# A change to a kernel

A Trainium2 kernel in Tile. Each change is traced through the code before it is run; then its result is given, and at the end why.

## The inputs

From the reference program:

~~~python
D_MODEL = 1024
BATCH = 1
SEQ = 512
DEPTH = 1
D_MIX = D_MODEL
D_A = D_MIX // 2
D_B = D_MIX - D_A
N_HEADS_A = 8
HEAD_DIM_A = D_A // N_HEADS_A
N_GROUPS_B = 8
GROUP_DIM_B = D_B // N_GROUPS_B
CHUNK = 128
CONV_WIDTH = 31
D_IN = 2 * D_A + 2 * D_B
D_FF = -(-8 * D_MODEL // (3 * 256)) * 256
N_MOD = 6
EPS = 1e-6
DEPTH_2 = 2
HEAD_DIM = 64
FOX_HEADS = 8
NSA_HEADS = 8
NSA_KV_GROUPS = 2
NSA_GROUP_SIZE = NSA_HEADS // NSA_KV_GROUPS
CMP_BLOCK = 32
CMP_STRIDE = 16
SLC_BLOCK = 64
N_SELECT = 16
WINDOW = 512
Q_BLOCK = 128
POOL_WINDOWS = (2, 4, 8, 16)
POOL_GROUP = D_MODEL // len(POOL_WINDOWS)
FFN_HIDDEN = -(-8 * D_MODEL // (3 * 256)) * 256
RMS_EPS = 1e-6
NEG_INF = -1e30
BIG = 1e30
N_EVEN = (DEPTH_2 + 1) // 2
N_ODD = DEPTH_2 // 2
MIX_WIDTH = (FOX_HEADS + NSA_HEADS) * HEAD_DIM
KV_DIM = NSA_KV_GROUPS * HEAD_DIM
IN_COLS = sum(IN_SIZES)
_drawn_inputs = setup_inputs
def setup_inputs(seed=0):
    out = dict(first_inputs(seed))
    for name, value in second_inputs(seed + 1).items():
        if name != "x":
            out[name + "_2"] = value
    return out
def setup_inputs(seed=0):
    import zlib
    import numpy as np
    out = dict(_drawn_inputs(seed))
    spreads = {}
    factors = {'b_in': 4.644, 'a_ln_g': 4.483, 'a_ln_b': 8.0, 'b_conv_b': 4.27, 'b_gn_b': 6.684}
    for name, (base, spread) in spreads.items():
        noise = np.random.default_rng([zlib.crc32(name.encode()), seed]).standard_normal(out[name].shape)
        drawn = base * np.exp(spread * noise) if base else spread * noise
        out[name] = __import__('jax').numpy.asarray(drawn.astype(out[name].dtype))
    for name, factor in factors.items():
        out[name] = (out[name] * factor).astype(out[name].dtype)
    return out
~~~

## The kernel

This version passes the check below. Parts that the changes do not touch are left out, as marked.

~~~python
from collections import deque
from contextlib import ExitStack, nullcontext
from functools import partial
import concourse.bass as bass
import concourse.tile as tile
from concourse import mybir
from concourse._compat import with_exitstack
F32 = mybir.dt.float32
F32R = mybir.dt.float32r
AF = mybir.ActivationFunctionType
OP = mybir.AluOpType
AX = mybir.AxisListType
PSUM = bass.MemoryType.PSUM
P = 128
S = 512
D = 1024
KD = 8
FF = 2816
KF = 22
KF0 = 14
HS = 256
EPS = 1e-6
HALVES = ((0, 256), (256, 512))
FULL = ((0, 512),)
NB = 41
class Ordered:
    def __init__(self, tc, eng):
        self.tc, self.eng, self.on = tc, eng, False
    def __getattr__(self, name):
        f = getattr(self.eng, name)
        def g(*a, **k):
            ins = f(*a, **k)
            if self.on:
                self.tc.keep_in_program_order(ins)
            return ins
        return g
@with_exitstack
def body(ctx: ExitStack, tc: tile.TileContext, I: dict, out, dbg=None):
    nc = tc.nc
    cp = ctx.enter_context(tc.tile_pool(name="cp", bufs=1))
    ar = ctx.enter_context(tc.tile_pool(name="ar", bufs=NB))
    tp = ctx.enter_context(tc.tile_pool(name="tp", bufs=1))
    ps = ctx.enter_context(tc.tile_pool(name="ps", bufs=1, space=PSUM))
    V, G, SC, TE = (Ordered(tc, e) for e in (nc.vector, nc.gpsimd, nc.scalar, nc.tensor))
    def ordered(on):
        V.on = SC.on = TE.on = on
    def A(name, dt=F32):
        return ar.tile([P, 2, S], dt, tag="m", name=name)
    def T(name="t"):
        return tp.tile([P, S], F32, tag="t", name=name, bufs=4)
    def SQ():
        return tp.tile([P, S], F32, tag="sq", name="sq", bufs=3)
    def ACC():
        return tp.tile([P, S], F32, tag="acc", name="acc", bufs=3)
    def small(w, name):
        return tp.tile([P, w], F32, tag=f"sm{w}", name=name, bufs=6)
    def MM():
        return ps.tile([P, S], F32, tag="mm", name="mm", bufs=4)
    def ST():
        return ps.tile([P, S], F32, tag="st", name="st", bufs=2)
    def AXP():
        return ps.tile([P, S], F32, tag="ax", name="ax", bufs=2)
    def act(o, i, f=AF.Identity, **kw):
        return SC.activation(o, i, f, **kw)
    def stt(o, a, s, b, op0, op1):
        return V.scalar_tensor_tensor(o, a, s, b, op0=op0, op1=op1)
    def tt(o, a, b, op):
        return V.tensor_tensor(o, a, b, op=op)
    def ts(o, a, s, op, s2=None, op2=None):
        if op2 is None:
            return V.tensor_scalar(o, a, s, None, op0=op)
        return V.tensor_scalar(o, a, s, s2, op0=op, op1=op2)
    def dump(name, tiles):
        if dbg is not None and name in dbg:
            for k, t in enumerate(tiles):
                nc.sync.dma_start(dbg[name][:, k, :], t)
    ident = cp.tile([P, P], F32, name="ident")
    ones = cp.tile([P, P], F32, name="ones")
    epsc = cp.tile([P, 1], F32, name="epsc")
    V.memset(ones, 1.0)
    V.memset(epsc, EPS)
    G.affine_select(ident, ones, pattern=[[-1, P]], compare_op=OP.is_equal, fill=0.0, base=0, channel_multiplier=1)
    vecs = {}
    def flat(apx):
        n = len(apx.shape)
        letters = "abcde"[:n]
        return apx.rearrange(f"{' '.join(letters)} -> ({' '.join(letters)})") if n > 1 else apx
    def load_vecs(gi, grp):
# ... lines 89 to 93 left out
        def turn():
            pt = ST()
            TE.transpose(pt[:, :r0], rt[:r0, :P], ident[:r0, :r0])
            col = cp.tile([P, r0], F32, name=f"col{gi}")
            V.tensor_copy(col, pt[:, :r0])
            c0 = 0
            for name, src, n in grp:
                vecs[name] = col[:, c0:c0 + n]
                c0 += n
        return turn
# ... lines 104 to 112 left out
    def ada_load(w, c0):
        sl = []
        for ch in range(2):
            for b in range(2):
                a = A("adaw").rearrange("p a c -> p (a c)").rearrange("p (k m) -> p k m", k=4)
                cs = slice(c0 + ch * HS, c0 + (ch + 1) * HS)
                nc.sync.dma_start(a, w[b * S:(b + 1) * S, cs].rearrange("(k p) m -> p k m", p=P))
                sl.append(a)
        return sl
    cact = cp.tile([P, KD], F32, name="cact")
    c32 = cp.tile([P, KD, 32], F32, name="c32")
    mod = cp.tile([P, 64], F32, name="mod")
    def ada_pair(sl, col, bias, bank=MM):
        pq = bank()
        for ch in range(2):
            for b in range(2):
                for j in range(4):
                    yield TE.matmul(pq[32 * j:32 * j + 32, ch * HS:(ch + 1) * HS], lhsT=c32[:, 4 * b + j, :], rhs=sl[2 * ch + b][:, j, :],
                                    start=(b == 0), stop=(b == 1))
        sb = T("adasb")
        act(sb, pq, AF.Copy)
        pt = ST()
        for j in range(4):
            yield TE.transpose(pt[:, j * P:(j + 1) * P], sb[:, j * P:(j + 1) * P], ident)
        rd = small(4, "rd")
        V.tensor_reduce(rd, pt.rearrange("p (j q r) -> p j q r", j=4, q=4)[:, :, :, 0], axis=AX.X, op=OP.add)
        tt(mod[:, col:col + 4], rd, bias, OP.add)
    X = cp.tile([P, KD, S], F32, name="X")
    class Weights:
        def __init__(self, look):
            self.look = look
            self.specs, self.loaded, self.ready, self.done = [], [], [], 0
            self.pool = False
        def plan(self, parts, kt, ncols):
            self.specs.append((parts, kt, ncols, self.pool))
        def load(self):
            parts, kt, ncols, pool = self.specs[self.done]
            n = kt * ncols
            def fl(t):
                return t.rearrange("p a c -> p (a c)")[:, :n]
            def v(t):
                return fl(t).rearrange("p (k m) -> p k m", k=kt)
# ... lines 155 to 159 left out
            def split():
                wh = A("wh", F32R)
                wl = A("wl", F32R)
                act(fl(wh), fl(raw), AF.Copy)
                (G if pool else V).tensor_tensor(fl(wl), fl(raw), fl(wh).bitcast(F32), op=OP.subtract)
                self.ready.append((v(wh), v(wl), kt))
            self.loaded.append(split)
        def _emit(self):
            if not self.loaded:
                self.load()
            self.loaded.pop(0)()
        def ahead(self, n):
            while (self.done < len(self.specs) or self.loaded) and len(self.ready) < n:
                self._emit()
        def take(self):
            r = self.take_()
            self.ahead(self.look)
            return r
        def take_(self):
            self.ahead(1)
            return self.ready.pop(0)
    W = Weights(3)
    W.pool = True
    def rows_of(w, k0, kt, c0, n):
        return w[k0 * P:(k0 + kt) * P, c0:c0 + n].rearrange("(k p) m -> p k m", p=P)
    def plan_cols(w, k0, kt, c0, n):
        W.plan([(0, P, 0, n, rows_of(w, k0, kt, c0, n))], kt, n)
# ... lines 187 to 195 left out
    for k0 in (0, 4):
        for g in range(4):
            plan_cols(I["w_out"][0], k0, 4, g * HS, HS)
    W.pool = False
    def plan_ffn(gate, up, down, pool=False):
        def gu(m):
            plan_cols(gate, 0, 8, m * P, P)
            plan_cols(up, 0, 8, m * P, P)
        def dn(m, k0, kts):
            for kt in kts:
                plan_cols(down, k0, kt, m * P, P)
                k0 += kt
# ... lines 208 to 215 left out
        for m in range(KD):
            dn(m, KF0, (8,))
    plan_ffn(I["w_ffn_in"][0][:, :FF], I["w_ffn_in"][0][:, FF:], I["w_ffn_out"][0], True)
    awi = I["attn_w_in_2"][0]
    FQ, FK, FV, FFG, NQ, KC, VC, KS, VS, KW, VW, NG = 0, 512, 1024, 1536, 1544, 2056, 2184, 2312, 2440, 2568, 2696, 2824
# ... lines 221 to 246 left out
    def wk(slabs):
        for wh, wl, kt in slabs:
            for k in range(kt):
                yield wh[:, k], wl[:, k]
    def drain(it):
        deque(it, maxlen=0)
    class Opd:
        def __init__(self, n, name, lazy=False):
            self.t = [None if lazy else A(name, F32R) for _ in range(n)]
        def mm3s(self, o, k, wh, wl, c0, c1, start, stop):
            hh, hl = self.t[k][:, 0, c0:c1], self.t[k][:, 1, c0:c1]
            yield TE.matmul(o, lhsT=wh, rhs=hh, start=start, stop=False)
            yield TE.matmul(o, lhsT=wh, rhs=hl, start=False, stop=False)
            yield TE.matmul(o, lhsT=wl, rhs=hh, start=False, stop=stop)
        def mm3(self, *a):
            drain(self.mm3s(*a))
        def put(self, k, t, c0, c1, shift=None, scale=None, eng=V):
            hh, hl = self.t[k][:, 0, c0:c1], self.t[k][:, 1, c0:c1]
            if scale is not None:
                act(hh, t, AF.Copy, scale=scale)
                stt(hl, t, scale, hh.bitcast(F32), OP.mult, OP.subtract)
            elif shift is not None:
                act(hh, t, AF.Identity, bias=shift)
                stt(hl, t, shift, hh.bitcast(F32), OP.add, OP.subtract)
            else:
                act(hh, t, AF.Copy)
                eng.tensor_tensor(hl, t, hh.bitcast(F32), op=OP.subtract)
        def tok(self, k, i):
            return self.t[k][:, 0, i * P:(i + 1) * P], self.t[k][:, 1, i * P:(i + 1) * P]
    def mm_tile(o, op, slabs, c0, c1, k0=0):
        lst = list(wk(slabs))
        for k, (wh, wl) in enumerate(lst):
            op.mm3(o, k0 + k, wh, wl, c0, c1, k == 0, k == len(lst) - 1)
    def mm_tok(o, op, slabs, i):
        lst = list(wk(slabs))
        for k, (wh, wl) in enumerate(lst):
            th, tl = op.tok(k, i)
            TE.matmul(o, lhsT=th, rhs=wh, start=(k == 0), stop=False)
            TE.matmul(o, lhsT=tl, rhs=wh, start=False, stop=False)
            TE.matmul(o, lhsT=th, rhs=wl, start=False, stop=(k == len(lst) - 1))
    def rstd(acc, c0, c1, d):
        nt = (c1 - c0) // P
        pst = ST()
        for i in range(nt):
            TE.matmul(pst[:, i:i + 1], lhsT=acc[:, c0 + i * P:c0 + (i + 1) * P], rhs=ones[:, 0:1], start=True, stop=True)
        sd = small(4, "sd")
        act(sd[:, :nt], pst[:, :nt], AF.Sqrt, scale=1.0 / d, bias=epsc)
        rs = small(4, "rs")
        V.reciprocal(rs[:, :nt], sd[:, :nt])
        return rs
    def spread(rs, n):
        psb = ST()
        for i in range(n // P):
            TE.matmul(psb[:, i * P:(i + 1) * P], lhsT=rs[:, i:i + 1].to_broadcast([P, P]), rhs=ident, start=True, stop=True)
        return psb[:, :n]
    def stats(acc, c0, c1, d):
        return spread(rstd(acc, c0, c1, d), c1 - c0)
    def acc_sq(acc, first, src, c0, c1, **kw):
        if first:
            act(acc[:, c0:c1], src, AF.Square, **kw)
        else:
            q = SQ()
            act(q[:, c0:c1], src, AF.Square, **kw)
            tt(acc[:, c0:c1], acc[:, c0:c1], q[:, c0:c1], OP.add)
    def normed(hx, acc, c0, c1, g, shift):
        psb = stats(acc, c0, c1, D)
        for k in range(KD):
            t = T()
            stt(t[:, :c1 - c0], X[:, k, c0:c1], g[:, k:k + 1], psb, OP.mult, OP.mult)
            hx.put(k, t[:, :c1 - c0], c0, c1, None if shift is None else shift[:, k:k + 1])
    adaw = [None] * 4
    W.load()
    W.load()
    for p in (0, 2):
        adaw[p] = ada_load(ada, S * p)
    W.load()
    W.load()
    for p in (1, 3):
        adaw[p] = ada_load(ada, S * p)
    turn_2 = load_vecs(2, [("cw", I["b_conv_w"], 124)])
    turn_3 = load_vecs(3, [("norm2", I["norm2_g"], 8), ("normf", I["norm_f_g"], 8), ("conv_b", I["b_conv_b"], 4), ("gn_g", I["b_gn_g"], 4),
                           ("gn_b", I["b_gn_b"], 4), ("ona", I["out_norm_a_g"], 4), ("onb", I["out_norm_b_g"], 4), ("lng", I["a_ln_g"], 4),
                           ("lnb", I["a_ln_b"], 4), ("psc", I["pool_scale_2"], 8), ("adafb", I["ada_f_b"], 16), ("pe", I["nsa_cmp_pe_2"], 32)])
    ordered(True)
    turn_c()
    act(cact, vecs["c"], AF.Silu)
    V.tensor_copy(c32, cact.unsqueeze(2).to_broadcast([P, KD, 32]))
    acc = ACC()
    pend = None
    for k in range(KD):
        pt = AXP()
        for i in range(4):
            TE.transpose(pt[:, i * P:(i + 1) * P], xt[i][:, k // 4, (k % 4) * P:(k % 4 + 1) * P], ident)
        V.tensor_copy(X[:, k, :], pt)
        if pend is not None:
            tt(acc, acc, pend, OP.add)
        if k == 0:
            act(acc, X[:, k, :], AF.Square)
        else:
            pend = SQ()
            act(pend, X[:, k, :], AF.Square)
    tt(acc, acc, pend, OP.add)
    W.ahead(2)
    turn_1()
    adab = vecs["adab"]
    p0, p2 = ada_pair(adaw[0], 0, adab[:, 0:4], AXP), ada_pair(adaw[2], 8, adab[:, 8:12], AXP)
    for _ in range(16):
        next(p0)
    rs = rstd(acc, 0, S, D)
    for _ in range(8):
        next(p2)
    rsx = ACC()
    act(rsx, spread(rs, S), AF.Copy)
    for _ in range(8):
        next(p2)
    drain(p0)
    drain(p2)
    g1 = cp.tile([P, KD], F32, name="g1")
    hx = Opd(KD, "h")
    def front(q):
        ks = slice(4 * q, 4 * q + 4)
        stt(g1[:, ks], mod[:, 8 + 4 * q:12 + 4 * q], 1.0, vecs["norm1"][:, ks], OP.add, OP.mult)
        ts_ = {}
        for k in range(4 * q, 4 * q + 5):
            if k < 4 * q + 4:
                t = ts_[k] = T()
                stt(t, X[:, k], g1[:, k:k + 1], rsx, OP.mult, OP.mult)
                act(hx.t[k][:, 0], t, AF.Identity, bias=mod[:, k:k + 1])
            if k > 4 * q:
                stt(hx.t[k - 1][:, 1], ts_[k - 1], mod[:, k - 1:k], hx.t[k - 1][:, 0].bitcast(F32), OP.add, OP.subtract)
    front(0)
    bg = deque()
    def pump(n):
        for _ in range(min(n, len(bg))):
            bg.popleft()()
    adaq = deque([(ada, S * p, 4 * p, ("adab", 4 * p)) for p in (4, 5, 6, 7, 8, 9, 10, 11)] +
                 [(I["ada_f_w"], S * p, 48 + 4 * p, ("adafb", 4 * p)) for p in range(4)])
    adal = deque()
    def ada_next(load):
        if load and adaq:
            w, c0, col, b = adaq.popleft()
            adal.append((ada_load(w, c0), col, b))
        elif not load and adal:
            sl, col, (bn, b0) = adal.popleft()
            drain(ada_pair(sl, col, vecs[bn][:, b0:b0 + 4]))
    blk = cp.tile([P, P], F32, name="blk")
    G.memset(blk, 0.0)
    for e in range(2):
        G.memset(blk[64 * e:64 * e + 64, 64 * e:64 * e + 64], 1.0 / 64)
    accB = ACC()
    cv = [A("cv"), A("cv")]
    yb = [cv[c // 2][:, c % 2] for c in range(4)]
    gl = [A("glu"), A("glu")]
    glu = [gl[c // 2][:, c % 2] for c in range(4)]
    last_tap = []
    def conv(cs, c0, c1):
        a = {}
        n = c1 - c0
        nt = n // P
        per = S // n
        banks = {}
        def first(c):
            b, o = divmod(cs.index(c), per)
            if o == 0:
                banks[b] = AXP()
            a[c] = banks[b][:, o * n:(o + 1) * n]
            with tc.issue_after(last_tap[-1]) if last_tap else nullcontext():
                ts(a[c], glu[c][:, c0:c1], cw[:, 30, c:c + 1], OP.mult, vecs["conv_b"][:, c:c + 1], OP.add)
        def tap(c, lag):
            b = max(c0, lag)
            ins = stt(a[c][:, b - c0:], glu[c][:, b - lag:c1 - lag], cw[:, 30 - lag, c:c + 1], a[c][:, b - c0:], OP.mult, OP.add)
            if lag == 30:
                last_tap.append(ins.ins)
        v = cv[cs[0] // 2][:, :, c0:c1]
        def wide(t):
            return t.rearrange("p (x t) -> p x t", x=per)
        zs = [(x0, v[:, x0:x0 + per], []) for x0 in range(0, len(cs), per)]
        def center():
            for x0, vx, z in zs:
                V.tensor_copy(vx, wide(banks[x0 // per]))
                pm = ST()
                for x in range(per):
                    TE.matmul(pm[:, x * n:(x + 1) * n], lhsT=blk, rhs=vx[:, x], start=True, stop=True)
                z.append(T("z"))
                tt(wide(z[0]), vx, wide(pm), OP.subtract)
        def scaled():
            pst = ST()
            for x0, vx, z in zs:
                q = SQ()
                act(q, z[0], AF.Square)
                for j in range(4):
                    TE.matmul(pst[:, 2 * (4 * x0 // per + j):2 * (4 * x0 // per + j) + 2], lhsT=q[:, j * P:(j + 1) * P],
                              rhs=blk.rearrange("p (e x) -> p e x", e=2)[:, :, 0], start=True, stop=True)
            m = 8 * len(zs)
            sd, rs = small(16, "sd16"), small(16, "rs16")
            act(sd[:, :m], pst[:, :m], AF.Sqrt, bias=epsc)
            V.reciprocal(rs[:, :m], sd[:, :m])
            for x0, vx, z in zs:
                pb = ST()
                for j in range(4):
                    for e in range(2):
                        r = 2 * (4 * x0 // per + j) + e
                        TE.matmul(pb[64 * e:64 * e + 64, j * P:(j + 1) * P], lhsT=rs[:, r:r + 1].to_broadcast([P, 64]), rhs=ident,
                                  start=True, stop=True)
                tt(z[0], z[0], pb, OP.mult)
        def closing():
            for x0, vx, z in zs:
                for x in range(per):
                    c = cs[x0 + x]
                    act(vx[:, x], wide(z[0])[:, x], AF.Silu, scale=vecs["gn_g"][:, c:c + 1], bias=vecs["gn_b"][:, c:c + 1])
                if per == 1:
                    acc_sq(accB, x0 == 0, vx[:, 0], c0, c1)
                else:
                    q = SQ()
                    act(wide(q), vx, AF.Square)
                    for x in range(per):
                        tt(accB[:, c0:c1], accB[:, c0:c1], wide(q)[:, x], OP.add)
        return ([partial(first, c) for c in cs] + [partial(tap, c, lag) for lag in range(1, 31) for c in cs] +
                [center, scaled, closing])
    def glu_out(c, pv, pg):
        sg = T("sg")
        act(sg, pg, AF.Sigmoid, bias=bin_[:, 12 + c:13 + c])
        stt(glu[c], pv, bin_[:, 8 + c:9 + c], sg, OP.add, OP.mult)
    def wave1():
        for h in ((0, 1), (2, 3)):
            for k in range(4):
                for x in h:
                    wh, wl, _ = sl[x]
                    yield from hx.mm3s(wave[x], k, wh[:, k], wl[:, k], 0, S, k == 0, False)
    def first_wave():
        w = wave1()
        for p in (1, 3):
            pair = ada_pair(adaw[p], 4 * p, adab[:, 4 * p:4 * p + 4], AXP)
            for n in range(16):
                yield next(pair)
                if n % 4 == 3:
                    for _ in range(4):
                        yield next(w)
            yield from pair
        yield from w
    def second_wave():
        for x in range(4):
            wh, wl, _ = sl[x]
            for k in range(4, 8):
                yield from hx.mm3s(wave[x], k, wh[:, k], wl[:, k], 0, S, False, k == 7)
    W.ahead(4)
    sl = [W.take_() for _ in range(4)]
    wave = [MM() for _ in range(4)]
    drain(first_wave())
    front(1)
    drain(second_wave())
    ordered(False)
    W.ahead(3)
    bin_ = vecs["b_in"]
    turn_2()
    turn_3()
    cw = vecs["cw"].rearrange("p (t c) -> p t c", c=4)
    for c in range(2):
        glu_out(c, wave[2 * c], wave[2 * c + 1])
    bg.extend(conv((0, 1), 0, S))
    bvs = A("bvs")
    bvb, bs = bvs[:, 0], bvs[:, 1]
    nc.sync.dma_start(bvb, I["b_in"][0:1, 512:1024].to_broadcast([P, S]))
    bs = bs.rearrange("p (h t) -> p h t", h=4)
    for e in range(2):
        nc.sync.dma_start(bs[64 * e:64 * e + 64], I["a_spatial_b"][0].rearrange("(h e) t -> e h t", e=2)[e:e + 1].to_broadcast([64, 4, P]))
    wsr = A("wsr")
    wsT = A("wsT")
    nc.sync.dma_start(wsr.rearrange("p a (h s) -> p (a h) s", h=4), I["a_spatial_w"][0].rearrange("h t s -> t h s"))
    G.affine_select(wsr, wsr, pattern=[[0, 8], [-1, P]], compare_op=OP.is_ge, fill=0.0, base=0, channel_multiplier=1)
    turn_4 = load_vecs(4, [("ng2", I["norm_g_2"], 64)])
    pump(6)
    for c in (2, 3):
        sv, sg_ = [W.take()], [W.take()]
        pv, pg = MM(), MM()
        mm_tile(pv, hx, sv, 0, S)
        pump(5)
        mm_tile(pg, hx, sg_, 0, S)
        glu_out(c, pv, pg)
        pump(9)
        ada_next(True)
    for c0, c1 in HALVES:
        bg.extend(conv((2, 3), c0, c1))
    vv = [A("vt"), A("vt")]
    vt = [vv[i // 2][:, i % 2] for i in range(4)]
    vsum = cp.tile([P, 4, 2], F32, name="vsum")
    for g in range(2):
        sl = [W.take(), W.take()]
        for i in range(4):
            pv = MM()
            mm_tok(pv[:, :HS], hx, sl, i)
            t = T("vb")
            tt(t[:, :HS], pv[:, :HS], bvb[:, g * HS:(g + 1) * HS], OP.add)
            act(vt[i][:, g * HS:(g + 1) * HS], t[:, :HS], AF.Gelu, accum_out=vsum[:, i, g:g + 1])
            pump(3)
        ada_next(False)
    for b in range(2):
        pt = ST()
        for h in range(4):
            TE.transpose(pt[:, h * P:(h + 1) * P], wsr[:, b, h * P:(h + 1) * P], ident)
        act(wsT[:, b], pt, AF.Copy)
    turn_4()
    pr = ST()
    for h in range(8):
        hp, e = divmod(h, 2)
        TE.matmul(pr[64 * e:64 * e + 64, hp * P:(hp + 1) * P], lhsT=ones[:, :64], rhs=wsT[:, h // 4, (h % 4) * P:(h % 4 + 1) * P], start=True, stop=True)
    for hp in range(4):
        stt(bs[:, hp], pr[:, hp * P:(hp + 1) * P], vecs["lnb"][:, hp:hp + 1], bs[:, hp], OP.mult, OP.add)
    nmu = cp.tile([P, 4], F32, name="nmu")
    V.tensor_reduce(nmu, vsum, axis=AX.X, op=OP.add)
    ts(nmu, nmu, -1.0 / 512, OP.mult)
    vss = cp.tile([P, 4], F32, name="vss")
    for i in range(4):
        q = SQ()
        act(q, vt[i], AF.Square, bias=nmu[:, i:i + 1], accum_out=vss[:, i:i + 1])
    act(vss, vss, AF.Sqrt, scale=1.0 / 512, bias=epsc)
    vrs = cp.tile([P, 4], F32, name="vrs")
    V.reciprocal(vrs, vss)
    tt(nmu, nmu, vrs, OP.mult)
    uu = [A("uT"), A("uT")]
    uT = [uu[c // 2][:, c % 2] for c in range(4)]
    for c in range(4):
        sl = [W.take()]
        pu = MM()
        mm_tile(pu, hx, sl, 0, S)
        act(uT[c], pu, AF.Gelu, bias=bin_[:, c:c + 1])
        act(vt[c], vt[c], AF.Identity, scale=vrs[:, c:c + 1], bias=nmu[:, c:c + 1])
        pump(7)
        if c > 1:
            ada_next(True)
    accA = ACC()
    for hp in range(4):
        pm = MM()
        for c in range(4):
            for e in range(2):
                h = 2 * hp + e
                TE.matmul(pm[64 * e:64 * e + 64, c * P:(c + 1) * P], lhsT=vt[c][:, h * 64:h * 64 + 64],
                          rhs=wsT[:, h // 4, (h % 4) * P:(h % 4 + 1) * P], start=True, stop=True)
        t = T("sp")
        stt(t.rearrange("p (c t) -> p c t", c=4), pm.rearrange("p (c t) -> p c t", c=4), vecs["lng"][:, hp:hp + 1],
            bs[:, hp].unsqueeze(1).to_broadcast([P, 4, P]), OP.mult, OP.add)
        tt(uT[hp], uT[hp], t, OP.mult)
        acc_sq(accA, hp == 0, uT[hp], 0, S)
        ada_next(False)
        if hp < 2:
            ada_next(True)
        pump(10)
    pump(max(0, len(bg) - 67))
    dump("ya", uT)
    g2 = cp.tile([P, KD], F32, name="g2")
    stt(g2, mod[:, 32:40], 1.0, vecs["norm2"], OP.add, OP.mult)
    gf = cp.tile([P, KD], F32, name="gf")
    hy = Opd(KD, "hy")
    def hy_put(k0, acc_, src, g, c0, c1, eng):
        psb = stats(acc_, c0, c1, 512)
        for k in range(4):
            t = T()
            n = c1 - c0
            stt(t[:, :n], src[k][:, c0:c1], g[:, k:k + 1], psb, OP.mult, OP.mult)
            hy.put(k0 + k, t[:, :n], c0, c1, eng=eng)
    def halved(ms):
        return [(m, c0, c1) for c0, c1 in HALVES for m in ms]
    def run(seq, n_of, step, close, before_b=None):
        left = {h: n_of for h in HALVES}
        for m, c0, c1 in seq:
            step(m, c0, c1)
            for h in HALVES:
                if c0 <= h[0] and h[1] <= c1:
                    left[h] -= 1
                    if left[h] == 0:
                        if h == HALVES[1]:
                            W.ahead(6)
                        close(*h)
    def lazy(per):
        cache = {}
        def get(m):
            if m not in cache:
                cache[m] = [W.take() for _ in range(per)]
            return cache[m]
        return get
    def gate_up_step(op, hid, get):
        def f(m, c0, c1):
            n = c1 - c0
            sl = get(m)
            if hid.t[m] is None:
                hid.t[m] = A("hid", F32R)
            pg, pu = MM(), MM()
            mm_tile(pg[:, :n], op, sl[:1], c0, c1)
            mm_tile(pu[:, :n], op, sl[1:], c0, c1)
            t = T("silu")
            act(t[:, :n], pg[:, :n], AF.Silu)
            p = T("prod")
            tt(p[:, :n], t[:, :n], pu[:, :n], OP.mult)
            hid.put(m, p[:, :n], c0, c1)
        return f
    def ffn(op, dn0, dn1, close, mid=None, each=None):
        hid = Opd(KF, "hid", lazy=True)
        get = lazy(2)
        gu = gate_up_step(op, hid, get)
# ... lines 646 to 651 left out
        def down0(m):
            o = MM()
            mm_tile(o, hid, [W.take(), W.take()], 0, S)
            dn0(m, o)
# ... lines 656 to 663 left out
        def down1(m, c0, c1):
            o = MM()
            mm_tile(o[:, :c1 - c0], hid, get2(m), c0, c1, KF0)
            dn1(m, o[:, :c1 - c0], c0, c1)
        run([(m, 0, S) for m in range(3)] + halved(range(3, KD)), KD, down1, close)
    def plain_ffn(op, gate, nxt, each):
        accx = ACC()
        def dn0(m, o):
            stt(X[:, m], o, gate[:, m:m + 1], X[:, m], OP.mult, OP.add)
        def dn1(m, o, c0, c1):
            stt(X[:, m, c0:c1], o, gate[:, m:m + 1], X[:, m, c0:c1], OP.mult, OP.add)
            acc_sq(accx, m == 0, X[:, m, c0:c1], c0, c1)
        ffn(op, dn0, dn1, lambda c0, c1: nxt(accx, c0, c1), each=each)
    class Post:
        def __init__(self, g, nxt, last=False):
            self.mg = [A("mg") for _ in range(4)]
            self.g, self.nxt = g, nxt
            self.accm = ACC()
            self.accx = None if last else ACC()
        def m(self, k, c0, c1):
            return self.mg[k // 2][:, k % 2, c0:c1]
        def close(self, c0, c1):
            psb = stats(self.accm, c0, c1, D)
            for k in range(0, KD, 2):
                t = T()
                for kk in range(k, k + 2):
                    stt(t[:, (kk - k) * HS:(kk - k + 1) * HS], self.m(kk, c0, c1), self.g[:, kk:kk + 1], psb, OP.mult, OP.mult)
                tt(X[:, k:k + 2, c0:c1], X[:, k:k + 2, c0:c1], t.rearrange("p (k t) -> p k t", k=2), OP.add)
                if self.accx is not None:
                    for kk in range(k, k + 2):
                        acc_sq(self.accx, kk == 0, X[:, kk, c0:c1], c0, c1)
            self.nxt(self.accx, c0, c1)
    def post_ffn(op, g, nxt, last=False, mid=None):
        st = {}
        def dn0(m, o):
            if "p" not in st:
                st["p"] = Post(g, nxt, last)
            act(st["p"].m(m, 0, S), o, AF.Copy)
        def dn1(m, o, c0, c1):
            p = st["p"]
            mv = p.m(m, c0, c1)
            tt(mv, mv, o, OP.add)
            acc_sq(p.accm, m == 0, mv, c0, c1)
        ffn(op, dn0, dn1, lambda c0, c1: st["p"].close(c0, c1), mid)
    def post_proj(mm, g, scale, nxt, one=False):
        p = Post(g, nxt)
        def step(m, c0, c1):
            o = MM()
            ov = o[:, :c1 - c0]
            mm(ov, m, c0, c1)
            if scale is None:
                act(p.m(m, c0, c1), ov, AF.Copy)
            else:
                act(p.m(m, c0, c1), ov, AF.Copy, scale=scale[:, m:m + 1])
            acc_sq(p.accm, m == 0, p.m(m, c0, c1), c0, c1)
        run(halved(range(KD)) if one else halved(range(4)) + halved(range(4, KD)), KD, step, p.close)
    nx = {}
    def to_norm(g, shift=None):
        nx["h"] = None
        def f(accx, c0, c1):
            if c0 == 0:
                nx["h"] = Opd(KD, "h")
            normed(nx["h"], accx, c0, c1, g, shift)
        return f
    accx = ACC()
    n2 = to_norm(g2, mod[:, 24:32])
    slabs = {}
    for c0, c1 in HALVES:
        hy_put(0, accA, uT, vecs["ona"], c0, c1, G)
        banks = [MM() for _ in range(4)]
        for k0 in (0, 4):
            if k0:
                pump(max(0, len(bg) - 65) if c0 == 0 else len(bg))
                hy_put(4, accB, yb, vecs["onb"], c0, c1, V)
            for g in range(4):
                if (k0, g) not in slabs:
                    slabs[k0, g] = W.take()
                wh, wl, _ = slabs[k0, g]
                for e in range(2):
                    m = 2 * g + e
                    ov = banks[g][:, e * HS:(e + 1) * HS]
                    cs = slice(e * P, (e + 1) * P)
                    for k in range(4):
                        for n, ins in enumerate(hy.mm3s(ov, k0 + k, wh[:, k, cs], wl[:, k, cs], c0, c1, k0 + k + e == 0, k0 + k + e == 8)):
                            if k0 + k + n == 0:
                                tc.keep_in_program_order(ins)
                    pump(4)
                for m in (2 * g, 2 * g + 1) if k0 else ():
                    stt(X[:, m, c0:c1], banks[g][:, (m % 2) * HS:(m % 2 + 1) * HS], mod[:, 16 + m:17 + m], X[:, m, c0:c1], OP.mult, OP.add)
                    acc_sq(accx, m == 0, X[:, m, c0:c1], c0, c1)
        n2(accx, c0, c1)
    dump("yb", yb)
    dump("x1", [X[:, k] for k in range(KD)])
    ng2 = vecs["ng2"].rearrange("p (l i k) -> p l i k", l=2, i=4)
    def to_block2(accx, c0, c1):
        psb = stats(accx, c0, c1, D)
        if c0 == 0:
            nx["h"], nx["acc"] = Opd(KD, "h"), ACC()
            stt(gf, mod[:, 56:64], 1.0, vecs["normf"], OP.add, OP.mult)
        for k in range(KD):
            t = T()
            n = c1 - c0
            stt(t[:, :n], X[:, k, c0:c1], gf[:, k:k + 1], psb, OP.mult, OP.mult)
            act(X[:, k, c0:c1], t[:, :n], AF.Identity, bias=mod[:, 48 + k:49 + k])
            acc_sq(nx["acc"], k == 0, X[:, k, c0:c1], c0, c1)
        normed(nx["h"], nx["acc"], c0, c1, ng2[:, 0, 0], None)
    def ada_rest(m):
        if m < 9:
            ada_next(True)
        if 3 < m < 10:
            ada_next(False)
    plain_ffn(nx["h"], mod[:, 40:48], to_block2, ada_rest)
    dump("xf", [X[:, k] for k in range(KD)])
    hu = nx["h"]
    kvt = A("kvt")
    ks, kw = kvt[:, 0], kvt[:, 1]
    t2 = A("t2")
    get4 = lazy(1)
    def evac_kv(m, o, c0, c1):
        if m >= 2:
            V.tensor_copy(kvt[:, m - 2, c0:c1], o)
            return
        rv = t2[:, m].rearrange("p (g t) -> p g t", g=2)
        ov = o.rearrange("p (t r) -> p r t", r=2)
        for g in range(2):
            for q in range(2):
                V.tensor_copy(rv[64 * q:64 * q + 64, g, c0 // 2:c1 // 2], ov[64 * g:64 * g + 64, q, :])
    for m, c0, c1 in halved(range(4)):
        o = MM()
        mm_tile(o[:, :HS], hu, get4(m), c0, c1)
        evac_kv(m, o[:, :HS], c0, c1)
    vsw = A("vsw")
    ffz = cp.tile([P, 4, 8], F32, name="ffz")
    gat = cp.tile([P, 4, 24], F32, name="gat")
    sl = [W.take() for _ in range(3)]
    for i in range(4):
        o = MM()
        mm_tok(o[:, :288], hu, sl, i)
        V.tensor_copy(vsw[:, i // 2, (i % 2) * HS:(i % 2 + 1) * HS], o[:, :HS])
        V.tensor_copy(ffz[:, i, :], o[:, 256:264])
        act(gat[:, i, :], o[:, 264:288], AF.Sigmoid)
    def pair_proj(dst, scale=None):
        o = MM()
        mm_tile(o, hu, [W.take()], 0, S)
        if scale is None:
            V.tensor_copy(dst, o)
        else:
            act(dst, o, AF.Copy, scale=scale)
# ... lines 812 to 815 left out
    bfb = cp.tile([P, 8], F32, name="bfb")
    nc.scalar.dma_start(bfb, I["fox_b_f_2"].to_broadcast([P, 8]))
    lf = cp.tile([P, 4, 8], F32, name="lf")
    e1 = cp.tile([P, 4, 8], F32, name="e1")
    e2 = cp.tile([P, 4, 8], F32, name="e2")
    e3 = cp.tile([P, 4, 8], F32, name="e3")
    tt(ffz, ffz, bfb.unsqueeze(1).to_broadcast([P, 4, 8]), OP.add)
    ts(e1, ffz, 0.0, OP.min)
    ts(e2, ffz, 0.0, OP.max)
    tt(e2, e1, e2, OP.subtract)
    act(e2, e2, AF.Exp)
    ts(e3, e2, 1.0, OP.add)
    act(lf, e3, AF.Ln)
    tt(lf, e1, lf, OP.subtract)
    stt(e1, e3, 1.0, e2, OP.subtract, OP.subtract)
    V.reciprocal(e3, e3)
    tt(e1, e1, e3, OP.mult)
    tt(lf, lf, e1, OP.add)
    misc = A("misc")
    ut, crow = misc[:, 0], misc[:8, 1]
    G.memset(ut, 1.0)
    G.affine_select(ut[:, :P], ut[:, :P], pattern=[[1, P]], compare_op=OP.is_ge, fill=0.0, base=0, channel_multiplier=-1)
    pc = AXP()
    for j in range(4):
        TE.matmul(pc[:8, j * P:], lhsT=lf[:, j, :], rhs=ut[:, :S - j * P], start=(j == 0), stop=(j == 3))
    V.tensor_copy(crow, pc[:8, :])
    pt = AXP()
    for i in range(4):
        TE.transpose(pt[:, 8 * i:8 * i + 8], crow[:, i * P:(i + 1) * P], ident[:8, :8])
    nct = cp.tile([P, 4, 8], F32, name="nct")
# ... lines 846 to 849 left out
    dist, vcp = dv[:, 0], dv[:, 1]
    G.iota(dist, pattern=[[-1, S]], base=384, channel_multiplier=1, allow_small_or_imprecise_dtypes=True)
    G.affine_select(dist, dist, pattern=[[-1, S]], compare_op=OP.is_ge, fill=1e33, base=384, channel_multiplier=1)
    pe = vecs["pe"].rearrange("p (b j) -> p b j", b=2)
    kcT = cp.tile([P, 32], F32, name="kcT")
    V.memset(kcT, 0.0)
    V.memset(vcp, 0.0)
    w2 = cp.tile([64, 2, 64], F32, name="w2")
    nc.scalar.dma_start(w2, I["nsa_cmp_w2_2"][0].rearrange("b e d -> e b d"))
    for b in range(2):
# ... lines 860 to 863 left out
        for q in range(2):
            for g in range(2):
                tt(xx[:, 8 * q:8 * q + 8, 31 * g:31 * g + 31], t2v[:, :, g, q:q + 31],
                   pe[:, b, 8 * q:8 * q + 8].unsqueeze(2).to_broadcast([P, 8, 31]), OP.add)
        ph = AXP()
        for j in range(16):
            TE.matmul(ph[:64, :62], lhsT=w1[:, j, :], rhs=xx[:, j, :], start=(j == 0), stop=(j == 15))
        gz = T("gz")
        act(gz[:64, :62], ph[:64, :62], AF.Gelu_apprx_tanh)
        pk = AXP()
        if b == 0:
            for g in range(2):
                TE.matmul(pk[64 * g:64 * g + 64, :31], lhsT=w2[:, 0, :], rhs=gz[:64, 31 * g:31 * g + 31], start=True, stop=True)
            V.tensor_copy(kcT[:, :31], pk[:, :31])
        else:
            for r in range(4):
                for g in range(2):
                    TE.matmul(pk[32 * r:32 * r + 31, 64 * g:64 * g + 64], lhsT=gz[:64, 31 * g:31 * g + 31], rhs=w2[:, 1, :],
                              start=True, stop=True, tile_position=(0, 32 * r))
                V.tensor_copy(vcp.rearrange("p (g r d) -> p g r d", g=2, r=4)[32 * r:32 * r + 31, :, r, :],
                              pk[32 * r:32 * r + 31, :P].rearrange("p (g d) -> p g d", g=2))
    slope = [2.0 ** -(h + 1) for h in range(8)]
    dcm = cp.tile([P, 4, 32], F32, name="dcm")
    G.iota(dcm, pattern=[[P, 4], [-16, 32]], base=-31, channel_multiplier=1, allow_small_or_imprecise_dtypes=True)
    G.affine_select(dcm, dcm, pattern=[[P, 4], [-16, 32]], compare_op=OP.is_ge, fill=1e33, base=-31, channel_multiplier=1)
    ptc = A("ptc")
    def compressed(i):
        o = [AXP(), AXP()]
        for h in range(8):
            g, r = divmod(h, 4)
            TE.matmul(o[g][:, 32 * r:32 * r + 32], lhsT=nq[r][64 * g:64 * g + 64, i * P:(i + 1) * P], rhs=kcT[64 * g:64 * g + 64, :],
                      start=True, stop=True)
        lg = T("lg")
        for h in range(8):
            stt(lg[:, 32 * h:32 * h + 32], dcm[:, i], slope[h], o[h // 4][:, 32 * (h % 4):32 * (h % 4) + 32], OP.mult, OP.add)
        lv = lg[:, :HS].rearrange("p (h n) -> p h n", h=8)
        mn = small(8, "mnc")
# ... lines 901 to 904 left out
        sm = small(8, "smc")
        V.tensor_reduce(sm, lv, axis=AX.X, op=OP.add)
        ts(sm, sm, 1e-30, OP.max)
        V.reciprocal(sm, sm)
        tt(sm, sm, gat[:, i, :].rearrange("p (h b) -> p h b", b=3)[:, :, 0], OP.mult)
        tt(lv, lv, sm.unsqueeze(2).to_broadcast([P, 8, 32]), OP.mult)
        tq = AXP()
        for g in range(2):
            TE.transpose(tq[:, g * P:(g + 1) * P], lg[:, g * P:(g + 1) * P], ident)
# ... lines 914 to 916 left out
    BLK = ((1, 384), (2, 0), (1, 0), (0, 0))
    def parts(big_, sm_):
        f = big_.rearrange("p a c -> p (a c)")
        return [f[:, 0:512], f[:, 512:1024], sm_]
    def scores(u):
        q, k, r0, bias, gate = u
        bw = parts(A("pw"), SQ())
        sc = [MM(), MM(), MM()]
        for i in (3, 2, 0, 1):
            b, off = BLK[i]
            w = P * (i + 1)
            TE.matmul(sc[b][:, off:off + w], lhsT=q[r0:r0 + 64, i * P:(i + 1) * P], rhs=k[r0:r0 + 64, :w], start=True, stop=True)
        bt = bias(bw)
        mn, sm = small(4, "mn"), small(4, "sm")
        pv = [None] * 4
        for i in (3, 2, 0, 1):
            b, off = BLK[i]
            w = P * (i + 1)
            p = bw[b][:, off:off + w]
            V.tensor_tensor_reduce(out=p, in0=sc[b][:, off:off + w], in1=bt[i], scale=1.0, scalar=1e30, op0=OP.add, op1=OP.min,
                                   accum_out=mn[:, i:i + 1])
            act(p, p, AF.Exp, bias=mn[:, i:i + 1], scale=-1.0, accum_out=sm[:, i:i + 1])
            pv[i] = p
        ts(sm, sm, 1e-30, OP.max)
        V.reciprocal(sm, sm)
        if gate is not None:
# ... lines 943 to 946 left out
    def transposed(pv):
        tw = parts(A("pt"), ACC())
        spots = [[(0, i, i * P) for i in range(4)], [(1, i, (i - 1) * P) for i in range(1, 4)] + [(3, 3, 384)], [(2, 2, 0), (2, 3, P)]]
        for b in range(3):
            o = AXP()
            for j, i, off in spots[b]:
                TE.transpose(o[:, off:off + P], pv[i][:, j * P:(j + 1) * P], ident)
# ... lines 954 to 959 left out
    def fox_bias(h):
        def f(bw):
            cb = AXP()
            TE.matmul(cb, lhsT=oneh[:, h, :], rhs=crow, start=True, stop=True)
            bt = [None] * 4
            for i in (3, 2, 0, 1):
# ... lines 966 to 983 left out
    for g in range(2):
        for i in range(4):
            def fv_step(g=g, i=i):
                if g not in fvs:
                    fvs[g] = [W.take(), W.take()]
                o = MM()
                mm_tok(o[:, :HS], hu, fvs[g], i)
                act(fv[i][:, g * HS:(g + 1) * HS], o[:, :HS], AF.Copy)
# ... lines 992 to 994 left out
    for p in range(4):
        st = {}
        def nsa_bias(e, p=p, st=st):
            def f(bw):
                if "t" not in st:
                    st["t"] = A("alibi")
                    for ee in range(2):
                        G.tensor_scalar(st["t"][:, ee], dist, slope[p + 4 * ee], None, op0=OP.mult)
                return [st["t"][:, e, 384 - P * i:S] for i in range(4)]
            return f
        br = []
        for bi, kk in enumerate((ks, kw)):
# ... lines 1007 to 1011 left out
            br.append(us)
        groups.append((p, True, p, br))
    for p in range(4):
        us = []
        for e in range(2):
            h = 2 * p + e
            us.append(((fq[p], fk[p], 64 * e, fox_bias(h), None), (lambda j, h=h: fv[j][:, h * 64:h * 64 + 64])))
        groups.append((4 + p, False, p, [us]))
    ot = Opd(KD, "ot", lazy=True)
    units_ = []
    for gi, (k, cmpb, p, br) in enumerate(groups):
# ... lines 1023 to 1026 left out
    def pv_pair(n):
        gi, bi, e, u, vf = units_[n]
        k, cmpb, p, br = groups[gi]
        first = bi == 0
        last = bi == len(br) - 1
        if first:
            acc_o[gi] = ST()
            if cmpb:
                for ee in range(2):
                    TE.matmul(acc_o[gi][64 * ee:64 * ee + 64, :], lhsT=vcp[:, (4 * ee + p) * 64:(4 * ee + p + 1) * 64], rhs=ptc[:, ee],
                              start=True, stop=False)
        o = acc_o[gi]
        for j in range(4):
# ... lines 1040 to 1042 left out
        if last:
            ot.t[k] = A("ot", F32R)
            ot.put(k, o, 0, S)
    nu = len(units_)
    for s in range(nu + 2):
        if s < nu:
# ... lines 1049 to 1058 left out
    geta = lazy(1)
    post_proj(lambda o, m, c0, c1: mm_tile(o, ot, geta(m), c0, c1), ng2[:, 0, 1], None, to_norm(ng2[:, 0, 2]))
    dump("ha0", [X[:, k] for k in range(KD)])
    icnt = cp.tile([P, 4, 16], F32, name="icnt")
    bands = {}
    def build_bands():
        G.iota(icnt, pattern=[[0, 4], [1, 16]], base=1, channel_multiplier=0, allow_small_or_imprecise_dtypes=True)
        for lv in range(4):
            ts(icnt[:, lv, :], icnt[:, lv, :], float(2 << lv), OP.min)
# ... lines 1068 to 1082 left out
    def to_pool(accx, c0, c1):
# ... lines 1084 to 1087 left out
        for i in range(i0, i0 + 2):
            x_ = A("xs")
            xs.append(x_)
            for j in range(2):
                o = AXP()
                for kk in range(4):
                    TE.transpose(o[:, kk * P:(kk + 1) * P], X[:, 4 * j + kk, i * P:(i + 1) * P], ident)
                act(x_[:, j], o, AF.Copy, scale=rs[:, i - i0:i - i0 + 1])
        def xk(i, k):
            return xs[i][:, k // 4, (k % 4) * P:(k % 4 + 1) * P]
# ... lines 1098 to 1110 left out
    def pool_mm(o, m, c0, c1):
        g, e = divmod(m, 2)
        wh, wl, _ = getp(g)[0]
        for kk in range(2):
            cs = slice(e * P, (e + 1) * P)
            plh.mm3(o, 2 * g + kk, wh[:, kk, cs], wl[:, kk, cs], c0, c1, kk == 0, kk == 1)
    post_proj(pool_mm, ng2[:, 1, 1], vecs["psc"], to_norm(ng2[:, 1, 2]), one=True)
    dump("ha1", [X[:, k] for k in range(KD)])
    def to_out(accx, c0, c1):
        for i in range(c0 // P, c1 // P):
            for j in range(2):
                o = AXP()
                for k in range(4):
                    TE.transpose(o[:, k * P:(k + 1) * P], X[:, 4 * j + k, i * P:(i + 1) * P], ident)
                t = T("ob")
                if j:
                    act(t, o, AF.Copy)
                else:
                    V.tensor_copy(t, o)
                nc.sync.dma_start(out[0, i * P:(i + 1) * P, j * S:(j + 1) * S], t)
    post_ffn(nx["h"], ng2[:, 1, 3], to_out, last=True)
_OUT = (1, 512, 1024)
def kernel(**inputs):
# ... lines 1134 to 1138 left out
    for name, a in inputs.items():
        a = np.ascontiguousarray(a)
        arrays[f"in_{name}_dram"] = a
        args[name] = nc.dram_tensor(f"in_{name}_dram", a.shape, mybir.dt.from_np(a.dtype), kind="ExternalInput").ap()
    out = nc.dram_tensor("out_0_dram", _OUT, F32, kind="ExternalOutput").ap()
# ... lines 1144 to 1148 left out
~~~

## The check

Each version is built for the chip and then run in the instruction-level simulator with its race detector on. The run must end, and the outputs must be finite and agree with the reference within bounds. A version can fail by a data race, a semaphore race, a deadlock, NaN or inf, wrong values, a read of memory that it has not written, or a refusal by the build. The simulator fills memory that was never written with NaN and refuses most reads of bytes that still belong to an earlier tile. Tile gives a tile its slot at its first write; tiles of one tag take their slots in the order in which the code first writes them, while other ready work may be reordered; a deadlock over slots is found when the kernel is built.

## Change 1, to the kernel above

~~~diff
--- before.py
+++ after.py
@@ -538,7 +538,7 @@
             t = T("vb")
             tt(t[:, :HS], pv[:, :HS], bvb[:, g * HS:(g + 1) * HS], OP.add)
             act(vt[i][:, g * HS:(g + 1) * HS], t[:, :HS], AF.Gelu, accum_out=vsum[:, i, g:g + 1])
-            pump(3)
+            pump(5)
         ada_next(False)
     for b in range(2):
         pt = ST()
@@ -571,7 +571,7 @@
         mm_tile(pu, hx, sl, 0, S)
         act(uT[c], pu, AF.Gelu, bias=bin_[:, c:c + 1])
         act(vt[c], vt[c], AF.Identity, scale=vrs[:, c:c + 1], bias=nmu[:, c:c + 1])
-        pump(7)
+        pump(10)
         if c > 1:
             ada_next(True)
     accA = ACC()
@@ -587,14 +587,11 @@
             bs[:, hp].unsqueeze(1).to_broadcast([P, 4, P]), OP.mult, OP.add)
         tt(uT[hp], uT[hp], t, OP.mult)
         acc_sq(accA, hp == 0, uT[hp], 0, S)
+    pump(max(0, len(bg) - 68))
+    for _ in range(2):
         ada_next(False)
-        if hp < 2:
-            ada_next(True)
-        pump(10)
-    pump(max(0, len(bg) - 67))
+        ada_next(True)
     dump("ya", uT)
-    g2 = cp.tile([P, KD], F32, name="g2")
-    stt(g2, mod[:, 32:40], 1.0, vecs["norm2"], OP.add, OP.mult)
     gf = cp.tile([P, KD], F32, name="gf")
     hy = Opd(KD, "hy")
     def hy_put(k0, acc_, src, g, c0, c1, eng):
@@ -726,7 +723,6 @@
             normed(nx["h"], accx, c0, c1, g, shift)
         return f
     accx = ACC()
-    n2 = to_norm(g2, mod[:, 24:32])
     slabs = {}
     for c0, c1 in HALVES:
         hy_put(0, accA, uT, vecs["ona"], c0, c1, G)
@@ -734,6 +730,12 @@
         for k0 in (0, 4):
             if k0:
                 pump(max(0, len(bg) - 65) if c0 == 0 else len(bg))
+                if c0 == 0:
+                    ada_next(False)
+                    ada_next(False)
+                    g2 = cp.tile([P, KD], F32, name="g2")
+                    stt(g2, mod[:, 32:40], 1.0, vecs["norm2"], OP.add, OP.mult)
+                    n2 = to_norm(g2, mod[:, 24:32])
                 hy_put(4, accB, yb, vecs["onb"], c0, c1, V)
             for g in range(4):
                 if (k0, g) not in slabs:
~~~

### Trace

1. The diff in order.
 - `pump(3)` becomes `pump(5)` in the V-projection loop, and `pump(7)` becomes `pump(10)` in the u loop: more conv closures (tags "ax", "st", "t", "sq", "sm16") run there.
 - The hp loop loses `ada_next` and `pump(10)`. After it come `pump(max(0, len(bg) - 68))` and two rounds of `ada_next(False)`, `ada_next(True)` (tags "m", "mm", "t", "st", "sm4").
 - `g2` and its `stt` over `mod[:, 32:40]` leave their place, and so does `n2`.
 - In the mixer loop, at `k0 == 4` and `c0 == 0`, two `ada_next(False)` calls are inserted, then `g2`, its `stt` and `n2`, all ahead of `hy_put(4, ...)`.

2. Conv closure count. One `conv` call with two channels returns 2 + 60 + 3 = 65 closures, so three calls give 195.
 - Pumped before the V loop: `pump(6)` plus 2 × (5 + 9) = 34. With both halves queued, 161 remain.
 - The V loop takes 8 × 5 = 40, leaving 121. The u loop takes 4 × 10 = 40, leaving 81. The next pump takes 13, leaving 68.
 - The 68 are the third call's 65 plus center, scaled and closing of the `(2, 3)` call on columns 0 to 256.
 - During `c0 == 0, k0 == 0` there are 8 pumps of 4, leaving 36. The three closers run in the first of them, so `accB` and `yb` for the first half are written before `hy_put(4, ...)` in code order. The guard `len(bg) - 65` is then negative and pumps nothing.
 - On the second half, the 8 pumps at `k0 == 4` of the first half take 32 of the 36, and the remaining 4 go at the first pump of `c0 == 256`. Its closers therefore precede `hy_put(4)` there. The counts are sound.

3. Modulation count: does `g2` read written columns? The queue order is p = 4 to 11, then the four final ones.
 - The `c in (2, 3)` loop loads p = 4, 5. The V loop's two `ada_next(False)` calls consume them, writing mod 16:24.
 - The u loop loads 6, 7 at c = 2, 3. The two new rounds consume 6, load 8, consume 7, load 9, so mod 24:32 is written.
 - `adal` therefore holds exactly two entries, p = 8 and 9, on reaching the inserted calls. These write mod 32:36 and 36:40, the columns the `g2` `stt` reads.
 - Neither inserted call is empty. `n2` is bound on the first half before `n2(accx, c0, c1)` uses it. Under their names the values are right. Six entries remain in `adaq`, as before the change, for `ada_rest`.

4. The tiles taken by the inserted calls. `ada_next(False)` runs `drain(ada_pair(sl, col, vecs[bn][:, b0:b0 + 4]))` with no bank argument, so `bank=MM` and `pq = bank()` is an "mm" tile. That tag has `bufs=4`, each one a [128, 512] fp32 bank.
 - Just before, `banks = [MM() for _ in range(4)]` was made. The `k0 == 0` trip wrote all four: g = 0, 1, 2, 3, with two 256-column groups each.
 - Their last readers are the `stt(X[:, m, c0:c1], banks[g][...])` lines, which run only `if k0`, that is, later in this same `k0 == 4` trip.
 - At the inserted call all four slots therefore hold partial sums, and `pq` is a fifth tile of the tag.

5. Question: can `pq` simply wait while the remaining bank matmuls run ahead of it? Its first matmul needs one of the four `banks` released, hence that bank's `stt` pair, hence the `k0 == 4` matmuls into that bank.
 - Those matmuls read `hy.t[4..7]`, written by `hy_put(4, accB, ...)`. They do not read `mod` or `g2`, and the `stt` reads only `mod[:, 16 + m]`, complete since the V loop. `keep_in_program_order` covers only matmuls with `k0 + k + n == 0`, so it does not pin these.
 - By data alone, running them early is possible. The question moves to the slots that `hy_put` takes.

6. Tag "st" in code order. `ada_pair` makes `pt = ST()` and first writes it by transposing `sb`; `sb` is written by `act(sb, pq, AF.Copy)`. After both ada pairs, `hy_put(4, ...)` calls `stats`: `rstd` takes `pst = ST()` and `spread` takes `psb = ST()`.
 - Tiles of one tag are first written in the order in which the code writes them. `pst` therefore cannot be first written before `pt` of the ada pairs is, even if a slot is free.
 - `pt` needs `sb`, `sb` needs `pq`, and `pq` needs one of the four `banks` released.

7. Closing the chain by hand:
 - `pq` (p = 8) waits for the release of one of the four `banks`.
 - That release waits for that bank's X `stt` pair, which waits for the `k0 == 4` matmuls on `hy.t[4..7]`.
 - Those wait for `hy_put(4)`, whose `stt` reads `psb`.
 - `psb` comes after `pst`, which comes after ada `pt` in tag "st", which waits for `sb`, which waits for `pq`.

 This is a cycle. Tag "t" makes a second one: `T("adasb")` precedes the `T()` tiles of `hy_put(4)`, which hold the products feeding `hy.put`. Tag "sm4" does so again through `rd` before `sd` and `rs`.

8. Could any line break it? An empty `adal` would, but step 3 counts two entries. A free "mm" slot would, but four banks on four slots leave none. A different bank would: `first_wave`, with its four `wave` MM tiles live, passes `AXP` explicitly, and the inserted call does not. The two rounds placed after the hp loop stand before `banks` is made, with `pm` already read by its `stt`, so they are not part of the cycle.

9. Remaining places. The g2 `stt` is legal on VectorE with SBUF operands of shape [128, 8]. Holding p = 8, 9 keeps 8 "m" slots longer, through the creation of `hy`; the total of live tiles cannot be formed because weight-load lines are left out, and nothing depends on it here.

10. Weighing: the values and closure counts hold. The fifth "mm" tile, opened between the two halves of four open accumulations and ahead of the "st" and "t" tiles those accumulations need, gives a slot cycle on every schedule. The forecast is a deadlock found when the kernel is built.

Verdict before the run: it deadlocks (chance of passing: 4 in 100).

### Result

The version deadlocked.

~~~text
DeadlockException: Deadlock detected!
Tile mm_1735 (needed by I-1736, InstMatmult from kernel.py::32) is waiting for a slot of tag 'mm' (without tag= or offset=, a tile's tag is its name) of pool 'ps' (bufs=4); all of that tag's slots are held by mm_1548, mm_1549, mm_1550, mm_1551.
If the tiles on a line above must be live at the same time, raise bufs= for their tag or give some of them another tag.
  line 1146, in kernel: with tile.TileContext(nc) as tc:
~~~

## Trying a fix

Step 7 of the trace found this fault: mm_1735 is the `pq` of the first inserted `ada_next(False)`, and mm_1548 to mm_1551 are the four `banks` that fill bufs=4. A repair must give both inserted `pq` tiles another tag; step 8 names `AXP`.

~~~diff
--- before.py
+++ after.py
@@ -383,5 +383,5 @@
                  [(I["ada_f_w"], S * p, 48 + 4 * p, ("adafb", 4 * p)) for p in range(4)])
     adal = deque()
-    def ada_next(load):
+    def ada_next(load, bank=MM):
         if load and adaq:
             w, c0, col, b = adaq.popleft()
@@ -389,5 +389,5 @@
         elif not load and adal:
             sl, col, (bn, b0) = adal.popleft()
-            drain(ada_pair(sl, col, vecs[bn][:, b0:b0 + 4]))
+            drain(ada_pair(sl, col, vecs[bn][:, b0:b0 + 4], bank))
     blk = cp.tile([P, P], F32, name="blk")
     G.memset(blk, 0.0)
@@ -732,6 +732,6 @@
                 pump(max(0, len(bg) - 65) if c0 == 0 else len(bg))
                 if c0 == 0:
-                    ada_next(False)
-                    ada_next(False)
+                    ada_next(False, AXP)
+                    ada_next(False, AXP)
                     g2 = cp.tile([P, KD], F32, name="g2")
                     stt(g2, mod[:, 32:40], 1.0, vecs["norm2"], OP.add, OP.mult)
~~~

With 36 closures left, the third conv call holds one of the two "ax" slots and the second call's bank is past its center. Each `pq` can use the other slot in turn, so `sb`, `pt` and then `hy_put` proceed. The printed code gives about 36 live "m" tiles here against 41, plus likely one raw slab. That space and a hidden fault in the heavier pumping remain the risks; a pass is likely. Chance of passing: 86 in 100.

The patched version passed the check.

The pass bears out the cause and shows no second fault; the patched version was not run on a chip. The patch cures the fault for the check and keeps every part of the change.

"A repair must give both inserted `pq` tiles another tag" is too strong: calls placed ahead of `banks` would also remove the cycle. The raw slab in the forecast is a guess at left-out lines.

## Why change 1 failed

The deciding rule is in the stated check: tiles of one tag are first written in the order in which the code writes them. So the first writes of `hy_put(4, ...)` wait behind those of the inserted `ada_pair` calls, although no data joins them.

Before the change, every `ada_next(False)` ahead of the mixer stood before `banks` was made, when an "mm" slot could still come free without `hy_put(4, ...)`.

On a chip. The build stops while the instructions are being ordered, so no program exists and nothing reaches a chip.

The trace in hindsight. The forecast of a deadlock was right. Steps 4 to 7 decided it and hold. The message confirms the tag, the four holders and that a matmul into a fifth tile waits.

Recounted: 195 closures, 34 pumped, 161, 121, 81, then 68 and 36; two entries in `adal`, p = 8 and 9. The patched version, with the same pumps and ada schedule, passed, which agrees with the counts of steps 2 and 3 and shows that the "m" slots left open in step 9 suffice. The message names only tag "mm". The links through "st", "t" and "sm4" are read from the code, and no run tested any of them alone.

To carry over. When a helper that allocates from a pool tag is moved between the writes and the last reads of tiles of that tag, count the live tiles against `bufs`, and check whether their release depends on the helper's results, or on tiles of any tag whose first writes come after those of the helper's own tiles of that tag.
